# A change to a kernel

A Trainium2 kernel in raw Bass. Each change is traced through the code before it is run; then its result is given, and at the end why.

## The inputs

From the reference program:

~~~python
D_MODEL = 1024
BATCH = 1
SEQ = 256
DEPTH = 1
GRID_W = 64
CTX_LEN = 256
MLSTM_HEADS = 4
MLSTM_DH = 128
MLSTM_W = MLSTM_HEADS * MLSTM_DH
MLSTM_CHUNK = 64
QK_CONV = 3
N_GATES = 4 * MLSTM_HEADS
ATTN_HEADS = 8
KV_HEADS = 2
ATTN_DH = 64
ATTN_W = ATTN_HEADS * ATTN_DH
KV_W = KV_HEADS * ATTN_DH
GQA_GROUP = ATTN_HEADS // KV_HEADS
WINDOW = 128
ATTN_BLOCK = 128
ROPE_BASE = 10000.0
ROPE_AXIS_PAIRS = ATTN_DH // 4
MIX_W = MLSTM_W + ATTN_W
IN_SPLITS = (2 * MLSTM_W, 3 * MLSTM_W, 4 * MLSTM_W, 4 * MLSTM_W + N_GATES,
             4 * MLSTM_W + N_GATES + ATTN_W, 4 * MLSTM_W + N_GATES + ATTN_W + KV_W)
IN_COLS = 4 * MLSTM_W + N_GATES + ATTN_W + 2 * KV_W
D_FF = 2816
FFN_CONV = 3
EPS = 1e-6
DEPTH_2 = 2
N_EVEN = (DEPTH_2 + 1) // 2
N_ODD = DEPTH_2 // 2
CHUNK = 128
Q_BLOCK = 128
RET_HEADS = 8
RET_DK = 64
RET_DV = 64
RET_WIDTH = RET_HEADS * RET_DV
SSD_HEADS = 8
SSD_HEADDIM = 64
SSD_INNER = SSD_HEADS * SSD_HEADDIM
SSD_GROUPS = 2
SSD_STATE = 128
SSD_CONV = 5
def setup_inputs(seed=0):
    out = dict(first_inputs(seed))
    for name, value in second_inputs(seed + 1).items():
        if name != "x":
            out[name + "_2"] = value
    return out
def setup_inputs(seed=0):
    import zlib
    import numpy as np
    out = dict(_drawn_inputs(seed))
    spreads = {}
    factors = {'norm_mix': 8.0,
     'norm_ffn': 6.684,
     'qk_conv_b': 43.503,
     'mlstm_norm': 8.0,
     'attn_sink': 8.0,
     'ffn_conv_b': 8.0,
     'ssd_conv_b_2': 6.353,
     'ssd_d_2': 8.0,
     'ssd_norm_w_2': 7.917,
     'ret_gn_w_2': 8.0,
     'mla_q_norm_w_2': 8.0,
     'mla_kv_norm_w_2': 8.0,
     'final_norm_w_2': 7.741}
    for name, (base, spread) in spreads.items():
        noise = np.random.default_rng([zlib.crc32(name.encode()), seed]).standard_normal(out[name].shape)
        drawn = base * np.exp(spread * noise) if base else spread * noise
        out[name] = jnp.asarray(drawn.astype(out[name].dtype))
    for name, factor in factors.items():
        out[name] = (out[name] * factor).astype(out[name].dtype)
    return out
~~~

## The kernel

This version passes the check below. Parts that the changes do not touch are left out, as marked.

~~~python
from contextlib import ExitStack
import numpy as np
import concourse.bass as bass
from concourse import mybir
from concourse.alu_op_type import AluOpType as ALU
ACT = mybir.ActivationFunctionType
F32 = mybir.dt.float32
F32R = mybir.dt.float32r
AX_X = mybir.AxisListType.X
P = 128
D = 1024
KD = D // P
CTX = LAT = 256
TOK = CTX + LAT
TT = TOK // P
L0, L1 = CTX, TOK
EPS = 1e-6
NEG = -1e30
FF = 2816
KF = FF // P
SLOTS = 3
SLOT = KD * P
THIRDS = ((0, 8), (8, 15), (15, KF))
# ... lines 24 to 29 stand in the diff
LH, LN, LR, LV = 16, 64, 32, 64
LQ = LN + LR
def constant_tables():
# ... lines 33 to 36 left out
    after = np.where(s <= t, 0.0, NEG)
# ... lines 38 to 59 left out
def packed(parts):
    at, n = {}, 0
    for name, a in parts.items():
        at[name] = (n, n + a.shape[1])
# ... lines 64 to 69 left out
    def __init__(self, name, units, width, steps=1, takes=1, parts=1):
        self.name, self.units, self.width = name, units, width
        self.steps, self.takes, self.parts = steps, takes, parts
# ... lines 73 to 82 left out
def weight_phases():
# ... lines 84 to 92 left out
    out.append(Phase("qa", 4, KD * P))
    out.append(Phase("om", 4, KD * P))
# ... lines 95 to 102 stand in the diff
    out.append(Phase("ckv", 2, KD * P))
    out.append(Phase("kpe", 1, KD * P))
# ... lines 105 to 115 left out
        f.first_unit, f.first_step, f.first_taken = unit, step, taken
# ... lines 117 to 123 left out
        self.engine, self.sem, self.n = engine, sem, 0
    def then(self, instruction):
        self.n += 1
        instruction.then_inc(self.sem, 1)
        self.engine.wait_ge(self.sem, self.n)
def build(nc, dram, small_at, tables_at, layers=3):
    ph = weight_phases()
# ... lines 131 to 133 left out
    with ExitStack() as stack:
        def sb(name, shape):
            return stack.enter_context(nc.sbuf_tensor(name, shape, F32))
# ... lines 137 to 151 left out
        std = sb("std", [P, TOK])
        token_std = sb("token_std", [P, TT])
        token_inv = sb("token_inv", [P, TT])
        token_m = sb("token_m", [P, 2, 2 * MH])
        sq_sum = sb("sq_sum", [P, TOK])
        with nc.sbuf_tensor("arena", [P, ARENA], F32) as arena:
            pass
        with (nc.sbuf_tensor("hidden_hi", [P, KF, TOK], F32R) as hidden_hi,
              nc.sbuf_tensor("hidden_lo", [P, KF, TOK], F32R) as hidden_lo):
            pass
        stack.enter_context(nc.sbuf_tensor("arena_end", [P, ARENA], F32))
        with nc.sbuf_tensor("scratch", [P, 2 * KD * TOK], F32) as scratch:
            pass
        with (nc.sbuf_tensor("cq_hi", [P, 6, LAT], F32R) as cq_hi,
              nc.sbuf_tensor("cq_lo", [P, 6, LAT], F32R) as cq_lo,
              nc.sbuf_tensor("ckv_hi", [P, 2, TOK], F32R) as ckv_hi,
              nc.sbuf_tensor("ckv_lo", [P, 2, TOK], F32R) as ckv_lo):
# ... lines 169 to 174 stand in the diff
        bank += [stack.enter_context(nc.psum_tensor("bank5", [P, 512], F32))]
        cond_a = stack.enter_context(nc.psum_tensor("cond_a", [P, 1024], F32))
        bank += [cond_a[:, 0:512], cond_a[:, 512:1024]]
        silu_c = (cond_a, cond_b)
        def S(name, *dims):
            a, b = small_at[name]
            v = small[:, a:b]
            if dims:
                return v.rearrange("p (a b) -> p a b", a=dims[0])
            return v
        def tables(layer):
            at = tables_at[layer]
# ... lines 187 to 191 left out
        (C0, room0), (C1, room1), (C2, room2) = (tables(i) for i in range(3))
        ident, ones, halves = (fixed[:, i * P:(i + 1) * P] for i in range(3))
# ... lines 194 to 226 left out
        c = Carve(arena, 0, limit(1))
# ... lines 228 to 245 stand in the diff
        cq, ckv, kpe = c(6, LAT), c(2, TOK), c(TOK)
# ... lines 247 to 250 left out
        names = [
# ... lines 252 to 257 left out
            "conv_act", "lf_in", "lf_exp", "lf_ready", "cum_ready", "cum_taken", "rows_ready",
            "rows_taken", "ml_bcast", "ml_s", "ml_arg", "ml_e", "ml_p", "ml_num", "ml_h", "ml_sq",
# ... lines 260 to 268 stand in the diff
        ada_full = [sem(f"ada_full{i}") for i in range(SLOTS)]
        all_units = [(ph[n], u) for n in run for u in range(ph[n].units)]
# ... lines 271 to 275 left out
        def part_slot(part, f, j, k=None):
# ... lines 277 to 283 left out
        def bank_of(t):
            return bank[t % BANKS]
# ... lines 286 to 290 left out
        def parts(v, i):
            return v[:, i, :] if i < 2 else v[:, 2, (i - 2) * LAT:(i - 1) * LAT]
        def decay_bank(q):
            return (bank[3], bank[4], bank[7])[q % 3]
# ... lines 295 to 298 left out
        def _(sp):
# ... lines 300 to 341 left out
        def _(pe):
# ... lines 343 to 369 left out
            def linear(name, t0, t1, K=KD, hi=None, lo=None, M=P, gate=None):
                f = ph[name]
                hi, lo = (h_hi, h_lo) if hi is None else (hi, lo)
                n, parts = t1 - t0, f.parts
# ... lines 374 to 381 left out
                if gate and parts == 1:
                    first = min(BANKS, f.units)
                    for k in range(K):
                        gate(k)
                        for u in range(first):
# ... lines 387 to 390 left out
                            if k == K - 1:
                                last.then_inc(s["steps"], 1)
                for u in range(first, f.units):
                    pe.wait_ge(s["split"], f.first_unit + u + 1)
# ... lines 395 to 397 left out
                    if gate and u < parts > 1:
                        for k in range(k0, k1):
                            gate(k)
                            last = unit(u, k0, k1, (k,))
# ... lines 402 to 408 stand in the diff
                halves = name == "va_gates"
                for u in range(0, f.units, pair):
                    pe.wait_ge(s["split"], f.first_unit + u + pair)
# ... lines 412 to 422 left out
                    for i in range(TT):
# ... lines 424 to 428 left out
                        for k in range(K):
                            if gate and u == 0 and i == 0:
                                gate(k)
# ... lines 432 to 437 stand in the diff
                    for n, i in enumerate(order):
                        col = (d * TT + i) * heads
                        out = b[:, col:col + heads]
                        for e in range(n):
                            pe.matmul(out, ones, src[:, order[e], off[d]:off[d] + heads],
                                      start=(e == 0), stop=False)
                        last = pe.matmul(out, C("upto" if d == 0 else "since"),
                                         src[:, i, off[d]:off[d] + heads], start=(n == 0), stop=True)
                return last
            def gate_sums():
                pe.wait_ge(s["lf_ready"], 1)
# ... lines 449 to 506 left out
            def attention(m, a0, heads, q, k, v):
# ... lines 508 to 533 left out
                for a in range(count):
# ... lines 535 to 537 left out
                    if a % 2 and a > 2:
# ... lines 539 to 608 stand in the diff
                        pe.wait_ge(s["sd_p"], 4)
# ... lines 610 to 612 left out
                    for i in range(2, TT):
                        last = pe.matmul(bank[2][:, (i - 2) * LAT:(i - 1) * LAT],
# ... lines 615 to 642 stand in the diff
                    last = pe.matmul(bank[6][:, 0:LAT], ones, cq_sq(i), start=(i == 0), stop=(i == 5))
# ... lines 644 to 648 left out
            def ffn(n, t0, t1):
                feature_sums(t0, t1)
                linear(f"up{n}", t0, t1, gate=next_h())
                linear(f"down{n}", t0, t1, K=KF, hi=hidden_hi, lo=hidden_lo,
                       gate=lambda k: pe.wait_ge(s["hid_done"], KF * n + k + 1))
# ... lines 654 to 676 left out
            if layers == 1:
# ... lines 678 to 685 stand in the diff
            if layers == 2:
# ... lines 687 to 692 left out
            linear("uq", 0, LAT, K=6, hi=cq_hi, lo=cq_lo, M=LQ,
                   gate=lambda k: pe.wait_ge(s["lq_done"], 1))
# ... lines 695 to 716 left out
        def _(act):
            chain = Chain(act, s["scalar_order"])
            norms = [0]
            h_count = [0]
            rounded = [0]
            def round_next():
                q = rounded[0]
                rounded[0] += 1
                f, u = all_units[q]
                loaded(act, f, u)
                if q >= SLOTS:
                    f0, u0 = all_units[q - SLOTS]
                    act.wait_ge(s["steps"], f0.steps_after(u0))
                act.activation(part_slot(w_hi, f, u), raw_slot(f, u), ACT.Copy).then_inc(s["rounded"], 1)
            def phase(name, job=None, more=True):
                f = ph[name]
                for u in range(f.units):
                    q = f.first_unit + u + AHEAD
                    if q < len(all_units) and (more or u + AHEAD < f.units) and rounded[0] <= q:
                        round_next()
                    if job:
                        job(u)
# ... lines 739 to 768 left out
            def softplus_part(ready, x):
                act.wait_ge(s["lf_in"], ready)
                chain.then(act.activation(x, x, ACT.Exp))
                act.activation(x, x, ACT.Ln, bias=1.0).then_inc(s["lf_exp"], 1)
# ... lines 773 to 902 left out
            def silu_xbc(u):
                if u == 13:
                    act.wait_ge(s["taken"], ph["in1"].first_taken + 8)
                    act.wait_ge(s["steps"], ph["in1"].first_step + 12)
                    for q in range(4):
                        act.dma_start(swap_r[32 * q:32 * q + 32, :, :],
                                      t1[32 * (q ^ 1):32 * (q ^ 1) + 32, 0:8, L0:L1]).then_inc(s["swap_done"], 16)
                if 14 <= u < 22:
                    act.wait_ge(s["taken"], ph["in1"].first_taken + u - 5)
                    act.activation(t1[:, u - 6, :], t1[:, u - 6, :], ACT.Silu).then_inc(s["gn_act"], 1)
                if u >= 16:
                    act.wait_ge(s["taken"], ph["in1"].first_taken + u + 1)
                    act.activation(t1[:, u, :], conv1[:, u % 2, :], ACT.Silu).then_inc(s["conv_act"], 1)
# ... lines 916 to 961 stand in the diff
            shift_h(1, 1, True)
# ... lines 963 to 997 left out
        def _(pool):
            done = [0]
            def lows(stop):
                for q in range(done[0], stop):
                    f, u = all_units[q]
                    pool.wait_ge(s["rounded"], q + 1)
                    pool.tensor_tensor(part_slot(w_lo, f, u), raw_slot(f, u), part_slot(w_hi, f, u).bitcast(F32),
                                       ALU.subtract).then_inc(s["split"], 1)
                done[0] = stop
# ... lines 1007 to 1028 stand in the diff
            chain = Chain(dve, s["vector_order"])
            then = chain.then
            norms = [0]
            h_count = [0]
            def copy(out, in_):
                return dve.tensor_scalar(out, in_, 1.0, None, ALU.mult)
            def low(out, x, hi):
                return dve.tensor_tensor(out, x, hi.bitcast(F32), ALU.subtract)
            def product_in(f, u):
                dve.wait_ge(s["steps"], f.first_step + u + 1)
# ... lines 1039 to 1105 left out
                def lower(k):
                    dve.wait_ge(s["h_round"], h_count[0] + k + 1)
                    for a, b, m in sides:
                        last = dve.scalar_tensor_tensor(out=h_lo[:, k, a:b], in0=work[:, k % 3, a:b],
                                                        scalar=mod[:, n % 2, 24 * which + k, m:m + 1],
                                                        in1=h_hi[:, k, a:b].bitcast(F32),
                                                        op0=ALU.add, op1=ALU.subtract)
                    last.then_inc(s["h_split"], 1)
# ... lines 1114 to 1126 left out
            def each_product(name, body, start=0, stop=None):
                f = ph[name]
                takes = int(f.takes)
                for u in range(start, stop or f.units):
                    for i in range(takes):
                        product_in(f, u * takes + i)
                        body(u * takes + i, bank_of(f.first_taken + u * takes + i)).then_inc(s["taken"], 1)
                    carried(f, u)
            def taken(name):
                dve.wait_ge(s["taken"], ph[name].first_taken)
# ... lines 1137 to 1338 left out
            def mixer1():
# ... lines 1340 to 1342 left out
                def convolve(p, b):
                    i = p - 16
                    if i >= 2:
                        dve.wait_ge(s["conv_act"], 8 + i - 1)
# ... lines 1347 to 1350 left out
                each_product("in1", keep, 0, 12)
# ... lines 1352 to 1357 stand in the diff
                dve.wait_ge(s["tables_in"], 32)
                lat = t1[:, 0:8, L0:L1]
                cs, sn = (C1(x).unsqueeze(1).to_broadcast([P, KD, LAT]) for x in ("cos", "sin"))
# ... lines 1361 to 1432 stand in the diff
                        gl = g[:, L0:L1].unsqueeze(1).to_broadcast([P, 2, LAT])
                        gc = g[:, 0:L0].unsqueeze(1).to_broadcast([P, 2, LAT])
# ... lines 1435 to 1478 stand in the diff
                each_product("ckv", lambda p, b: copy(ckv[:, p, :], b[:, :]))
# ... lines 1480 to 1682 left out
~~~

## The check

Each version is built for the chip and then run in the instruction-level simulator with its race detector on. The run must end, and the outputs must be finite and agree with the reference within bounds. A version can fail by a data race, a semaphore race, a deadlock, NaN or inf, wrong values, a read of memory that it has not written, or a refusal by the build. The simulator fills memory that was never written with NaN and refuses most reads of bytes that still belong to an earlier tile. The race detector takes semaphore waits and drains, with what follows from them, as order. Queue order serves between TensorE's matmuls and transposes, except in the row-tile case below; on another engine it does not order a compute instruction's write after an earlier compute instruction's read, whatever the distance. It also counts as data races, when nothing orders them, two engines on one PSUM bank and 32-partition quadrant, reads included; two matmuls from different row tiles of one tiling mode into one bank and quadrant; and two Pool instructions in which different Q7 cores both read or both write the same 16 partitions, the cores being counted from each operand's start partition. A wait on an engine's compute instruction covers its earlier compute instructions. Most reads of SBUF or PSUM bytes last written under another tensor's name are refused, padding included.

## Change 1, to the kernel above

~~~diff
--- before.py
+++ after.py
@@ -24,6 +24,7 @@
 BANKS = 3
 ARENA = KF * 2 * TOK
 AHEAD = 2
+SPARE = 2944
 MH, MD = 4, 128
 AH, AD = 8, 64
 RH = 8
@@ -95,8 +96,8 @@
     out.append(Phase("out0", 8, KD * P))
     ffn(0)
     out.append(Phase("in1", 24, KD * P))
+    out.append(Phase("dt", 1, KD * 16, TT, TT))
     out.append(Phase("vr", 4, KD * P, 2, 2))
-    out.append(Phase("dt", 1, KD * 16, TT, TT))
     out.append(Phase("out1", 8, KD * P))
     ffn(1)
     out.append(Phase("cq", 6, KD * P))
@@ -169,6 +170,7 @@
             pass
         h_hi, h_lo = sbr("h_hi", [P, KD, TOK]), sbr("h_lo", [P, KD, TOK])
         work = sb("work", [P, 3, TOK])
+        spare = sb("spare", [P, SPARE])
         bank = [stack.enter_context(nc.psum_tensor(f"bank{i}", [P, 512], F32)) for i in range(3)]
         cond_b = stack.enter_context(nc.psum_tensor("cond_b", [P, 1024], F32))
         bank += [cond_b[:, 0:512], cond_b[:, 512:1024]]
@@ -228,18 +230,19 @@
         t1 = c(24, TOK)
         vr, y1 = c(TT, 512), c(8, TOK)
         dt, log_r, nega, decay_tmp = c(TT, 16), c(16), c(16), c(16)
-        c = Carve(scratch, 0, 8192)
-        xt, grow = c(TT, 512), c(2, TOK)
-        y_sq = Carve(scratch, c.at)(4, 512)
-        c2 = Carve(t1.rearrange("p a b -> p (a b)"))
-        ea, eb, pr = ([x(3, 512) for x in (c, c2)] for _ in range(3))
-        c = Carve(scratch, 0, 7680)
-        ra, rb, rp = ([c(*n), c(*n)] for n in ((3, 512), (2, LAT), (3, 512)))
         swap_r = y1[:, 0:4, :].rearrange("p a (b t) -> p (a b) t", b=2)
         conv1 = y1[:, 4:6, :]
-        c = Carve(scratch, 3072 + 3 * 3 * 512, 8192)
-        dtmp, la = c(TT, 16), c(TT, 16)
+        c = Carve(spare, 0, SPARE)
+        xt, dtmp, la, log_dt = c(TT, 512), c(TT, 16), c(TT, 16), c(TT, 16)
         gs, ngs = c(2, TT, RH), c(2, TT, RH)
+        grow = work[:, 0:2, :]
+        c = Carve(scratch, 0, 8192)
+        ra = [c(3, 512) for _ in range(5)]
+        rb = [y1[:, 4 + q, :].rearrange("p (a b) -> p a b", a=2) for q in range(3)]
+        ea = [ra[3], ra[4], ra[0], ra[1]]
+        c = Carve(t1.rearrange("p a b -> p (a b)"))
+        eb = [c(3, 512), c(3, 512)]
+        y_sq = vr
         c = Carve(arena, 0, limit(2))
         qh, kh, vl = c(LH, LAT), c(LH, TOK), c(TT, 1024)
         att2 = attention_memory(Carve(arena, c.at, limit(2)))
@@ -260,9 +263,9 @@
             "ml_sum", "ml_std", "ml_inv", "ml_spread", "ml_gate", "ml_y", "rope_ready",
             "att_s", "att_m", "att_e", "att_p", "att_t", "att_pt", "att_o", "att_y",
             "up_conv", "up_act", "hid_done",
-            "swap_done", "rt_sum", "sd_dt", "rt_s", "rt_arg", "rt_e", "rt_p", "rt_o", "rt_y",
-            "gn_mid", "gn_inv", "gn_in", "gn_sum", "gn_std", "gn_act", "gn_done", "sd_t", "sd_tt", "sd_b", "sd_s",
-            "sd_arg", "sd_e", "sd_p", "sd_o", "sd_y", "sn_in", "sn_sum", "sn_std",
+            "swap_done", "log_ready", "rt_sum", "sd_sum", "rt_s", "rt_e", "rt_p", "rt_o", "rt_y",
+            "gn_mid", "gn_inv", "gn_in", "gn_sum", "gn_std", "gn_act", "gn_done", "dt_ready", "dt_log", "sd_t", "sd_tt", "sd_b", "sd_s",
+            "sd_arg", "sd_e", "sd_p", "sd_o", "sd_y", "sn_in", "sn_sq", "sn_acc", "sn_sum", "sn_std", "sn_inv", "sn_spread",
             "lq_in", "lq_sum", "lq_std", "lq_done", "kpe_in", "kpe_done"]
         s = {n: sem(n) for n in names}
         full = [sem(f"slot_full{i}") for i in range(SLOTS)]
@@ -402,7 +405,7 @@
                     else:
                         last = unit(u, k0, k1, range(k0, k1))
                     last.then_inc(s["steps"], 1)
-            def token_linear(name, K=KD, hi=None, lo=None, gate=None):
+            def token_linear(name, K=KD, hi=None, lo=None, gate=None, after=None):
                 f = ph[name]
                 hi, lo = (h_hi, h_lo) if hi is None else (hi, lo)
                 pair = 2 if f.steps == 2 else 1
@@ -432,6 +435,8 @@
                             last = three(out, hi[:, k, i * P:(i + 1) * P], lo[:, k, i * P:(i + 1) * P],
                                          w_h[k], w_l[k], k == 0, k == K - 1)
                         last.then_inc(s["steps"], 1)
+                    if after:
+                        after(u)
             def cumulate(src, off, heads, b, C):
                 for d in range(2):
                     order = (0, 1, 2, 3) if d == 0 else (1, 0, 3, 2)
@@ -539,70 +544,66 @@
                         values(a // 2 - 1)
                 values(heads - 1)
             def mixer1():
-                def ret_scores(h):
-                    t, p0, b = h // 2, 64 * (h % 2), 3 * (h % 2)
-                    if h >= 2:
-                        pe.wait_ge(s["rt_p"], h - 1)
+                def ret_scores(p):
+                    if p:
+                        pe.wait_ge(s["rt_p"], 2 * p)
                     for i in range(2):
-                        pe.matmul(bank[b + i][:, :], t1[p0:p0 + 64, 4 + t, i * P:(i + 1) * P],
-                                  t1[p0:p0 + 64, t, :], start=True, stop=True)
+                        for e in range(2):
+                            r = slice(64 * e, 64 * e + 64)
+                            pe.matmul(bank[3 * e + i][:, :], t1[r, 4 + p, i * P:(i + 1) * P], t1[r, p, :],
+                                      start=True, stop=True)
                     for i in range(2, TT):
-                        last = pe.matmul(bank[b + 2][:, (i - 2) * LAT:(i - 1) * LAT],
-                                         t1[p0:p0 + 64, 4 + t, i * P:(i + 1) * P],
-                                         t1[p0:p0 + 64, t, L0:L1], start=True, stop=True)
+                        for e in range(2):
+                            r = slice(64 * e, 64 * e + 64)
+                            last = pe.matmul(bank[3 * e + 2][:, (i - 2) * LAT:(i - 1) * LAT],
+                                             t1[r, 4 + p, i * P:(i + 1) * P], t1[r, p, L0:L1], start=True, stop=True)
                     last.then_inc(s["rt_s"], 1)
-                def weighted(h, v, ready, taken, out, done, pr):
-                    t, p0 = h // 2, 64 * (h % 2)
-                    pe.wait_ge(ready, h + 1)
-                    if t >= 2 and h % 2 == 0:
-                        pe.wait_ge(taken, t - 1)
-                    b = bank[out + t % 2]
+                def weighted(p, v, ready, taken, out, done, probs):
+                    pe.wait_ge(ready, 2 * p + 2)
+                    if p >= 2:
+                        pe.wait_ge(taken, p - 1)
+                    b = bank[out + p % 2]
                     for i in range(TT):
-                        lat = i >= 2
-                        last = pe.matmul(b[p0:p0 + 64, L0 if lat else 0:L1], v[:, i, h * 64:(h + 1) * 64],
-                                         pr[h % 2][:, 2, (i - 2) * LAT:(i - 1) * LAT] if lat else pr[h % 2][:, i, :],
-                                         start=(i == 0), stop=(i == TT - 1))
+                        for e in range(2):
+                            h = 2 * p + e
+                            q = probs[h % len(probs)]
+                            lat = i >= 2
+                            last = pe.matmul(b[64 * e:64 * e + 64, L0 if lat else 0:L1], v[:, i, h * 64:(h + 1) * 64],
+                                             q[:, 2, (i - 2) * LAT:(i - 1) * LAT] if lat else q[:, i, :],
+                                             start=(i == 0), stop=(i == TT - 1))
                     last.then_inc(done, 1)
+                def spread(q):
+                    h, d = divmod(q, 2)
+                    if q >= 3:
+                        pe.wait_ge(s["sd_e"], q - 2)
+                    pe.matmul(decay_bank(q)[:, :], ident[0:RH, h:h + 1].to_broadcast([RH, P]), grow[0:RH, d, :],
+                              start=True, stop=True).then_inc(s["sd_b"], 1)
                 pe.wait_ge(s["rope_ready"], 2)
                 pe.wait_ge(s["taken"], ph["out1"].first_taken)
                 ret_scores(0)
-                for h in range(RH):
-                    if h + 1 < RH:
-                        ret_scores(h + 1)
-                    weighted(h, vr, s["rt_p"], s["rt_y"], 6, s["rt_o"], rp)
-                def turn_xs(i):
-                    for j in range(4):
-                        last = pe.transpose(bank[5 + i % 2][:, j * P:(j + 1) * P], t1[:, 16 + j, i * P:(i + 1) * P],
-                                            ident)
-                    last.then_inc(s["sd_t"], 1)
+                for p in range(RH // 2):
+                    if p + 1 < RH // 2:
+                        ret_scores(p + 1)
+                    weighted(p, vr, s["rt_p"], s["rt_y"], 6, s["rt_o"], ra)
+                pe.wait_ge(s["rows_taken"], 2)
+                spread(0)
+                spread(1)
                 pe.wait_ge(s["rt_y"], 4)
+                spread(2)
                 for i in range(4):
-                    pe.matmul(bank[i][:, :], C1("half_mean"), y1[:, i, :], start=True, stop=True)\
+                    pe.matmul(bank[(0, 1, 2, 5)[i]][:, :], C1("half_mean"), y1[:, i, :], start=True, stop=True)\
                       .then_inc(s["gn_sum"], 1)
-                pe.wait_ge(s["conv_act"], 8 + 8)
-                turn_xs(0)
-                turn_xs(1)
-                pe.wait_ge(s["lf_ready"], 2)
-                cumulate(la, (0, 8), RH, bank[7], C1).then_inc(s["cum_ready"], 1)
                 for i in range(4):
                     pe.wait_ge(s["gn_in"], i + 1)
-                    last = pe.matmul(bank[4][32 * i:32 * i + 32, :], C1("half_mean")[:, ::4], y_sq[:, i, :],
+                    last = pe.matmul(bank[6][32 * i:32 * i + 32, :], C1("half_mean")[:, ::4], y_sq[:, i, :],
                                      start=True, stop=True)
                 last.then_inc(s["gn_sum"], 1)
-                for i in range(2, TT):
-                    pe.wait_ge(s["sd_tt"], i - 1)
-                    turn_xs(i)
+                spread(3)
                 pe.wait_ge(s["gn_inv"], 1)
                 for i in range(4):
-                    pe.matmul(bank[i][:, :], halves[32 * i:32 * i + 32, :], std[32 * i:32 * i + 32, :],
+                    pe.matmul(bank[(0, 1, 2, 5)[i]][:, :], halves[32 * i:32 * i + 32, :], std[32 * i:32 * i + 32, :],
                               start=True, stop=True).then_inc(s["gn_sum"], 1)
-                pe.wait_ge(s["cum_taken"], 2)
-                pe.wait_ge(s["sd_tt"], TT)
-                for d in range(2):
-                    for i in range(TT):
-                        last = pe.matmul(bank[5 + d][0:RH, i * P:(i + 1) * P], gs[:, d, i, :], ident,
-                                         start=True, stop=True)
-                last.then_inc(s["rows_ready"], 1)
+                spread(4)
                 pe.wait_ge(s["gn_done"], 1)
                 def ssd_scores(g):
                     if g:
@@ -615,28 +616,43 @@
                                          t1[:, 20 + g, i * P:(i + 1) * P], t1[:, 22 + g, L0:L1],
                                          start=True, stop=True)
                     last.then_inc(s["sd_s"], 1)
-                def spread(q):
-                    h, d = divmod(q, 2)
-                    if q >= 3:
-                        pe.wait_ge(s["sd_e"], q - 2)
-                    pe.matmul(decay_bank(q)[:, :], ident[0:RH, h:h + 1].to_broadcast([RH, P]), grow[0:RH, d, :],
-                              start=True, stop=True).then_inc(s["sd_b"], 1)
                 ssd_scores(0)
-                pe.wait_ge(s["rows_taken"], 2)
-                for q in range(5):
-                    spread(q)
-                for h in range(RH):
-                    if h + 3 <= RH:
-                        spread(2 * h + 5)
-                    weighted(h, xt, s["sd_p"], s["sd_y"], 5, s["sd_o"], pr)
-                    if h + 4 <= RH:
-                        spread(2 * h + 6)
-                    if h == 3:
+                for p in range(RH // 2):
+                    for q in range(4 * p + 5, min(4 * p + 9, 2 * RH)):
+                        spread(q)
+                    weighted(p, xt, s["sd_p"], s["sd_y"], 5, s["sd_o"], ea)
+                    if p == 1:
                         ssd_scores(1)
-                for i in range(4):
-                    pe.wait_ge(s["sn_in"], i + 1)
-                    last = pe.matmul(bank[7][:, :], ones, y_sq[:, i, :], start=(i == 0), stop=(i == 3))
+                pe.wait_ge(s["sn_acc"], 4)
+                for i in range(TT):
+                    last = pe.matmul(bank[5][:, i:i + 1], y_sq[:, 0, i * P:(i + 1) * P], ones[:, 0:1],
+                                     start=True, stop=True)
                 last.then_inc(s["sn_sum"], 1)
+                pe.wait_ge(s["sn_inv"], 1)
+                for i in range(TT):
+                    last = pe.matmul(bank[5][:, i * P:(i + 1) * P], token_inv[:, i:i + 1].to_broadcast([P, P]), ident,
+                                     start=True, stop=True)
+                last.then_inc(s["sn_spread"], 1)
+            def ssd_prepare(u):
+                if u == 0:
+                    pe.wait_ge(s["conv_act"], 8 + 8)
+                    for i in range(TT):
+                        if i >= 2:
+                            pe.wait_ge(s["sd_tt"], i - 1)
+                        for j in range(4):
+                            last = pe.transpose(bank[5 + i % 2][:, j * P:(j + 1) * P],
+                                                t1[:, 16 + j, i * P:(i + 1) * P], ident)
+                        last.then_inc(s["sd_t"], 1)
+                    pe.wait_ge(s["lf_ready"], 2)
+                    cumulate(la, (0, 8), RH, bank[7], C1).then_inc(s["cum_ready"], 1)
+                else:
+                    pe.wait_ge(s["cum_taken"], 2)
+                    pe.wait_ge(s["sd_tt"], TT)
+                    for d in range(2):
+                        for i in range(TT):
+                            last = pe.matmul(bank[5 + d][0:RH, i * P:(i + 1) * P], gs[:, d, i, :], ident,
+                                             start=True, stop=True)
+                    last.then_inc(s["rows_ready"], 1)
             def latent_norms():
                 for i in range(6):
                     pe.wait_ge(s["lq_in"], i + 1)
@@ -678,8 +694,8 @@
                 return
             feature_sums(0, TOK)
             linear("in1", 0, TOK, gate=next_h())
-            token_linear("vr")
             token_linear("dt")
+            token_linear("vr", after=ssd_prepare)
             mixer1()
             linear("out1", 0, TOK, gate=next_h())
             ffn(1, 0, TOK)
@@ -916,46 +932,63 @@
             softplus_part(2, decay_tmp)
             act.activation(nega, S("a_log"), ACT.Exp).then_inc(s["lf_exp"], 1)
             phase("in1", silu_xbc)
-            phase("vr")
+            def keep_xs(i):
+                act.wait_ge(s["sd_t"], i + 1)
+                act.activation(xt[:, i, :], bank[5 + i % 2][:, :], ACT.Copy).then_inc(s["sd_tt"], 1)
             phase("dt")
+            softplus_part(3, dtmp)
+            act.wait_ge(s["dt_ready"], 1)
+            act.activation(log_dt, log_dt, ACT.Ln).then_inc(s["dt_log"], 1)
+            def ssd_prepare(u):
+                if u == 1:
+                    for i in range(TT):
+                        keep_xs(i)
+            phase("vr", ssd_prepare)
+            act.wait_ge(s["log_ready"], 1)
+            round_next()
+            def ret_decays(h):
+                if h >= 5:
+                    act.wait_ge(s["rt_o"], (h - 5) // 2 + 1)
+                if h >= 3:
+                    act.wait_ge(s["rt_sum"], h - 2)
+                a = ra[h % 5]
+                fwd, bwd = log_r[:, h:h + 1], log_r[:, RH + h:RH + h + 1]
+                act.activation(a[:, 0:2, 0:LAT], C1("dist_f", 2), ACT.Exp, scale=fwd)
+                act.activation(a[:, 2, :], C1("dist_b"), ACT.Exp, scale=bwd)
+                act.activation(a[:, 0:2, L0:L1], C1("far_f", 2), ACT.Exp, scale=fwd)
+                act.activation(rb[h % 3], C1("far_b", 2), ACT.Exp, scale=bwd).then_inc(s["rt_e"], 1)
+            act.wait_ge(s["steps"], ph["vr"].first_step + 8)
+            act.wait_ge(s["conv_act"], 16)
             for h in range(RH):
-                act.wait_ge(s["rt_arg"], h + 1)
-                a, b = ra[h % 2], rb[h % 2]
-                act.activation(a[:, 0:2, 0:LAT], a[:, 2, :].rearrange("p (a b) -> p a b", a=2), ACT.Exp)
-                for d, dst in ((0, a[:, 0:2, L0:L1]), (1, b)):
-                    last = act.activation(dst, C1("far_f" if d == 0 else "far_b", 2), ACT.Exp,
-                                          scale=log_r[:, d * RH + h:d * RH + h + 1])
-                last.then_inc(s["rt_e"], 1)
-            softplus_part(3, dtmp)
+                ret_decays(h)
+            def ssd_decays(q):
+                h, d = divmod(q, 2)
+                e = ea[h % 4] if d == 0 else eb[h % 2]
+                act.wait_ge(s["sd_arg"], q + 1)
+                far = decay_bank(q)[:, L0:L1]
+                for i in range(2):
+                    act.activation(e[:, i, 0:L0], e[:, i, 0:L0], ACT.Exp, bias=ngs[:, d, i, h:h + 1])
+                    act.activation(e[:, i, L0:L1], far, ACT.Exp, bias=ngs[:, d, i, h:h + 1])
+                for i in range(2, TT):
+                    part = e[:, 2, (i - 2) * LAT:(i - 1) * LAT]
+                    last = act.activation(part, part, ACT.Exp, bias=ngs[:, d, i, h:h + 1])
+                last.then_inc(s["sd_e"], 1)
+            ssd_decays(0)
+            ssd_decays(1)
             for i in range(4):
                 act.wait_ge(s["gn_mid"], i + 1)
                 act.activation(y_sq[:, i, :], y1[:, i, :], ACT.Square).then_inc(s["gn_in"], 1)
-            def keep_xs(i):
-                act.wait_ge(s["sd_t"], i + 1)
-                act.activation(xt[:, i, :], bank[5 + i % 2][:, :], ACT.Copy).then_inc(s["sd_tt"], 1)
-            keep_xs(0)
-            keep_xs(1)
             act.wait_ge(s["gn_sum"], 5)
-            act.activation(std[:, :], bank[4][:, :], ACT.Sqrt, bias=EPS).then_inc(s["gn_std"], 1)
-            for i in range(2, TT):
-                keep_xs(i)
-            for h in range(RH):
-                for d, e in ((0, ea[h % 2]), (1, eb[h % 2])):
-                    act.wait_ge(s["sd_arg"], 2 * h + d + 1)
-                    far = decay_bank(2 * h + d)[:, L0:L1]
-                    for i in range(2):
-                        act.activation(e[:, i, 0:L0], e[:, i, 0:L0], ACT.Exp, bias=ngs[:, d, i, h:h + 1])
-                        act.activation(e[:, i, L0:L1], far, ACT.Exp, bias=ngs[:, d, i, h:h + 1])
-                    for i in range(2, TT):
-                        part = e[:, 2, (i - 2) * LAT:(i - 1) * LAT]
-                        last = act.activation(part, part, ACT.Exp, bias=ngs[:, d, i, h:h + 1])
-                    last.then_inc(s["sd_e"], 1)
+            act.activation(std[:, :], bank[6][:, :], ACT.Sqrt, bias=EPS).then_inc(s["gn_std"], 1)
+            for q in range(2, 2 * RH):
+                ssd_decays(q)
             act.wait_ge(s["sn_sum"], 1)
-            act.activation(std[:, :], bank[7][:, :], ACT.Sqrt, scale=1.0 / 512, bias=EPS).then_inc(s["sn_std"], 1)
+            act.activation(token_std[:, :], bank[5][:, 0:TT], ACT.Sqrt, scale=1.0 / 512, bias=EPS)\
+               .then_inc(s["sn_std"], 1)
+            act.wait_ge(s["sd_o"], 4)
             round_h(lambda k: y1[:, k, :], 0, TOK)
             act.wait_ge(s["sd_y"], 4)
             silu_cond(2)
-            round_next()
             out_and_squares("out1", 0, TOK)
             rms_std(0, TOK)
             round_next()
@@ -1007,22 +1040,30 @@
             if layers == 1:
                 lows(len(all_units))
                 return
-            lows(ph["out1"].first_unit + AHEAD)
+            lows(ph["out1"].first_unit + AHEAD + 1)
             for h in range(RH):
                 pool.wait_ge(s["rt_e"], h + 1)
-                far = ra[h % 2][:, 0:2, L0:L1]
-                pool.tensor_tensor(far, far, rb[h % 2], ALU.add).then_inc(s["rt_sum"], 1)
+                near, far = ra[h % 5][:, 0:2, 0:LAT], ra[h % 5][:, 0:2, L0:L1]
+                pool.tensor_tensor(near, near, ra[h % 5][:, 2, :].rearrange("p (a b) -> p a b", a=2), ALU.mult)
+                pool.tensor_tensor(far, far, rb[h % 3], ALU.add).then_inc(s["rt_sum"], 1)
+            def square_sum(i):
+                pool.wait_ge(s["sn_in"], i + 1)
+                y = y1[:, 4 + i, :]
+                if i:
+                    pool.tensor_tensor(y_sq[:, i, :], y, y, ALU.mult).then_inc(s["sn_sq"], 1)
+                    pool.wait_ge(s["sn_sq"], i)
+                    pool.wait_ge(s["sn_acc"], i)
+                    pool.tensor_tensor(y_sq[:, 0, :], y_sq[:, 0, :], y_sq[:, i, :], ALU.add).then_inc(s["sn_acc"], 1)
+                else:
+                    pool.tensor_tensor(y_sq[:, 0, :], y, y, ALU.mult).then_inc(s["sn_acc"], 1)
             for h in range(RH):
-                pool.wait_ge(s["sd_e"], 2 * h + 1)
-                for i in range(TT):
-                    part = parts(ea[h % 2], i)
-                    weight = dt[:, i, h:h + 1].to_broadcast(list(part.shape))
-                    last = pool.tensor_tensor(part, part, weight, ALU.mult)
-                last.then_inc(s["sd_dt"], 1)
-            for k in range(KD):
-                pool.wait_ge(s["h_round"], 3 * KD + k + 1)
-                pool.tensor_tensor(h_lo[:, k, :], y1[:, k, :], h_hi[:, k, :].bitcast(F32),
-                                   ALU.subtract).then_inc(s["h_split"], 1)
+                pool.wait_ge(s["sd_e"], 2 * h + 2)
+                for i in range(3):
+                    last = pool.tensor_tensor(ea[h % 4][:, i, :], ea[h % 4][:, i, :], eb[h % 2][:, i, :], ALU.add)
+                last.then_inc(s["sd_sum"], 1)
+                if h in (4, 6):
+                    square_sum(h // 2 - 2)
+            square_sum(2)
             lows(len(all_units))
         @block.vector
         def _(dve):
@@ -1352,6 +1393,7 @@
                 dve.wait_ge(s["lf_exp"], 2)
                 then(dve.scalar_tensor_tensor(out=log_r, in0=lg, scalar=0.0, in1=decay_tmp, op0=ALU.min,
                                               op1=ALU.subtract))
+                dve.nop().then_inc(s["log_ready"], 1)
                 each_product("in1", keep, 12, 16)
                 each_product("in1", convolve, 16)
                 dve.wait_ge(s["swap_done"], 64)
@@ -1361,72 +1403,59 @@
                 dve.tensor_tensor(swap_r, swap_r, sn, ALU.mult)
                 then(dve.tensor_tensor(lat, lat, cs, ALU.mult))
                 dve.tensor_tensor(lat, lat, swap_r, ALU.add).then_inc(s["rope_ready"], 1)
-                each_product("vr", lambda p, b: copy(vr[:, p % TT, p // TT * 256:(p // TT + 1) * 256], b[:, 0:256]))
                 each_product("dt", lambda p, b: dve.tensor_tensor(dt[:, p, :], b[:, 0:16], S("dt_bias"), ALU.add))
-                taken("out1")
+                taken("vr")
                 minus_abs(dtmp, dt)
                 dve.wait_ge(s["rope_ready"], 2)
-                def ret_arguments(h):
-                    if h >= 2:
-                        dve.wait_ge(s["rt_p"], h - 1)
-                    arg = ra[h % 2][:, 2, :]
-                    then(dve.tensor_scalar(arg, C1("dist_b"), log_r[:, RH + h:RH + h + 1], None, ALU.mult))
-                    dve.scalar_tensor_tensor(out=arg, in0=C1("dist_f"), scalar=log_r[:, h:h + 1], in1=arg,
-                                             op0=ALU.mult, op1=ALU.add).then_inc(s["rt_arg"], 1)
-                ret_arguments(0)
-                for h in range(RH):
-                    if h + 1 < RH:
-                        ret_arguments(h + 1)
-                    a, q = ra[h % 2], rp[h % 2]
-                    dve.wait_ge(s["rt_sum"], h + 1)
-                    dve.wait_ge(s["rt_s"], h + 1)
-                    if h >= 2:
-                        dve.wait_ge(s["rt_o"], h - 1)
-                    sb0 = 3 * (h % 2)
-                    for i in range(2):
-                        dve.scalar_tensor_tensor(out=q[:, i, :], in0=bank[sb0 + i][:, :], scalar=0.125,
-                                                 in1=a[:, i, :], op0=ALU.mult, op1=ALU.mult)
-                    dve.scalar_tensor_tensor(
-                        out=q[:, 2, :].rearrange("p (a b) -> p a b", a=2),
-                        in0=bank[sb0 + 2][:, :].rearrange("p (a b) -> p a b", a=2), scalar=0.125,
-                        in1=a[:, 0:2, 0:LAT], op0=ALU.mult, op1=ALU.mult).then_inc(s["rt_p"], 1)
-                    if h % 2 and h > 1:
-                        dve.wait_ge(s["rt_o"], h - 1)
-                        copy(y1[:, h // 2 - 1, :], bank[6 + (h // 2 - 1) % 2][:, :]).then_inc(s["rt_y"], 1)
-                dve.wait_ge(s["rt_o"], RH)
-                copy(y1[:, 3, :], bank[7][:, :]).then_inc(s["rt_y"], 1)
-                dve.wait_ge(s["rt_y"], 4)
+                def keep_vr(p, b):
+                    return copy(vr[:, p % TT, p // TT * 256:(p // TT + 1) * 256], b[:, 0:256])
+                f = ph["vr"]
+                def vr_products(a, e):
+                    for p in range(a, e):
+                        product_in(f, p)
+                        keep_vr(p, bank_of(f.first_taken + p)).then_inc(s["taken"], 1)
+                vr_products(0, 1)
                 dve.wait_ge(s["lf_exp"], 4)
                 then(dve.scalar_tensor_tensor(out=dt, in0=dt, scalar=0.0, in1=dtmp, op0=ALU.max, op1=ALU.add))
+                dve.tensor_scalar(log_dt, dt, 1e-37, None, ALU.max).then_inc(s["dt_ready"], 1)
                 dve.scalar_tensor_tensor(out=la, in0=dt, scalar=-1.0,
                                          in1=nega.unsqueeze(1).to_broadcast([P, TT, 16]),
                                          op0=ALU.mult, op1=ALU.mult).then_inc(s["lf_ready"], 1)
-                for i in range(4):
-                    dve.wait_ge(s["gn_sum"], i + 1)
-                    dve.tensor_tensor(y1[:, i, :], y1[:, i, :], bank[i][:, :], ALU.subtract)\
-                       .then_inc(s["gn_mid"], 1)
+                vr_products(1, 4)
                 dve.wait_ge(s["cum_ready"], 2)
+                dve.wait_ge(s["dt_log"], 1)
                 cum = bank[7][:, 0:2 * TT * RH].rearrange("p (d i h) -> p d i h", d=2, i=TT)
-                dve.tensor_scalar(ngs, cum, -1.0, None, ALU.mult)
+                dve.tensor_tensor(ngs, log_dt.rearrange("p i (d h) -> p d i h", d=2), cum, ALU.subtract)
                 copy(gs, cum).then_inc(s["cum_taken"], 1)
-                dve.wait_ge(s["gn_std"], 1)
-                dve.reciprocal(std[:, :], std[:, :]).then_inc(s["gn_inv"], 1)
-                for i in range(4):
-                    dve.wait_ge(s["gn_sum"], 6 + i)
-                    last = dve.scalar_tensor_tensor(out=y_sq[:, i, :], in0=bank[i][:, :],
-                                                    scalar=S("gn_w")[:, i:i + 1], in1=y1[:, i, :],
-                                                    op0=ALU.mult, op1=ALU.mult)
-                then(last)
-                dve.wait_ge(s["gn_act"], 8)
-                dve.tensor_tensor(y1[:, 0:4, :], y_sq, t1[:, 8:12, :], ALU.mult).then_inc(s["gn_done"], 1)
-                dve.wait_ge(s["gn_done"], 1)
+                vr_products(4, 8)
                 dve.wait_ge(s["rows_ready"], 2)
                 copy(grow[0:RH, 0, :], bank[5][0:RH, :])
                 copy(grow[0:RH, 1, :], bank[6][0:RH, :]).then_inc(s["rows_taken"], 1)
+                taken("out1")
+                def keep_ret(p):
+                    dve.wait_ge(s["rt_o"], p + 1)
+                    copy(y1[:, p, :], bank[6 + p % 2][:, :]).then_inc(s["rt_y"], 1)
+                for h in range(RH):
+                    a, b = ra[h % 5], 3 * (h % 2)
+                    dve.wait_ge(s["rt_sum"], h + 1)
+                    dve.wait_ge(s["rt_s"], h // 2 + 1)
+                    then(dve.scalar_tensor_tensor(
+                        out=a[:, 2, :].rearrange("p (a b) -> p a b", a=2),
+                        in0=bank[b + 2][:, :].rearrange("p (a b) -> p a b", a=2), scalar=0.125,
+                        in1=a[:, 0:2, 0:LAT], op0=ALU.mult, op1=ALU.mult))
+                    for i in range(2):
+                        last = dve.scalar_tensor_tensor(out=a[:, i, :], in0=bank[b + i][:, :], scalar=0.125,
+                                                        in1=a[:, i, :], op0=ALU.mult, op1=ALU.mult)
+                    last.then_inc(s["rt_p"], 1)
+                    if h % 2 and h > 1:
+                        keep_ret(h // 2 - 1)
+                keep_ret(3)
                 def decay_arguments(h):
                     if h >= 2:
-                        dve.wait_ge(s["sd_p"], h - 1)
-                    for d, e in ((0, ea[h % 2]), (1, eb[h % 2])):
+                        dve.wait_ge(s["sd_sum"], h - 1)
+                    if h >= 4:
+                        dve.wait_ge(s["sd_o"], h // 2 - 1)
+                    for d, e in ((0, ea[h % 4]), (1, eb[h % 2])):
                         dve.wait_ge(s["sd_b"], 2 * h + d + 1)
                         g = decay_bank(2 * h + d)
                         mask = C1("after" if d == 0 else "before", 2)
@@ -1435,44 +1464,68 @@
                         dve.tensor_tensor(e[:, 0:2, 0:L0], gc, mask, ALU.add)
                         dve.tensor_tensor(e[:, 2, :].rearrange("p (a b) -> p a b", a=2), gl, mask, ALU.add)\
                            .then_inc(s["sd_arg"], 1)
+                dve.wait_ge(s["rt_o"], 4)
                 decay_arguments(0)
+                dve.wait_ge(s["rt_y"], 4)
+                for i in range(4):
+                    dve.wait_ge(s["gn_sum"], i + 1)
+                    dve.tensor_tensor(y1[:, i, :], y1[:, i, :], bank[(0, 1, 2, 5)[i]][:, :], ALU.subtract)\
+                       .then_inc(s["gn_mid"], 1)
+                dve.wait_ge(s["gn_std"], 1)
+                dve.reciprocal(std[:, :], std[:, :]).then_inc(s["gn_inv"], 1)
+                decay_arguments(1)
+                dve.wait_ge(s["gn_mid"], 4)
+                for i in range(4):
+                    dve.wait_ge(s["gn_sum"], 6 + i)
+                    last = dve.scalar_tensor_tensor(out=y1[:, i, :], in0=bank[(0, 1, 2, 5)[i]][:, :],
+                                                    scalar=S("gn_w")[:, i:i + 1], in1=y1[:, i, :],
+                                                    op0=ALU.mult, op1=ALU.mult)
+                then(last)
+                dve.wait_ge(s["gn_act"], 8)
+                dve.tensor_tensor(y1[:, 0:4, :], y1[:, 0:4, :], t1[:, 8:12, :], ALU.mult).then_inc(s["gn_done"], 1)
+                def gate_ssd(p):
+                    dve.wait_ge(s["sd_o"], p + 1)
+                    y = y1[:, 4 + p, :]
+                    dve.scalar_tensor_tensor(out=y, in0=t1[:, 16 + p, :], scalar=S("ssd_d")[:, p:p + 1],
+                                             in1=bank[5 + p % 2][:, :], op0=ALU.mult, op1=ALU.add)\
+                       .then_inc(s["sd_y"], 1)
+                    dve.wait_ge(s["sd_y"], p + 1)
+                    dve.tensor_tensor(y, y, t1[:, 12 + p, :], ALU.mult).then_inc(s["sn_in"], 1)
                 for h in range(RH):
-                    if h + 1 < RH:
-                        decay_arguments(h + 1)
-                    fwd, bwd, q = ea[h % 2], eb[h % 2], pr[h % 2]
-                    dve.wait_ge(s["sd_dt"], h + 1)
-                    dve.wait_ge(s["sd_e"], 2 * h + 2)
-                    for i in range(TT):
-                        last = dve.scalar_tensor_tensor(out=parts(bwd, i), in0=parts(bwd, i),
-                                                        scalar=dt[:, i, RH + h:RH + h + 1], in1=parts(fwd, i),
-                                                        op0=ALU.mult, op1=ALU.add)
-                    then(last)
+                    q = ea[h % 4]
+                    dve.wait_ge(s["sd_sum"], h + 1)
                     dve.wait_ge(s["sd_s"], h // 4 + 1)
-                    if h >= 2:
-                        dve.wait_ge(s["sd_o"], h - 1)
                     for i in range(3):
-                        last = dve.tensor_tensor(q[:, i, :], bwd[:, i, :], bank[i][:, :], ALU.mult)
+                        last = dve.tensor_tensor(q[:, i, :], q[:, i, :], bank[i][:, :], ALU.mult)
                     last.then_inc(s["sd_p"], 1)
+                    if h + 2 < RH:
+                        decay_arguments(h + 2)
                     if h % 2 and h > 1:
-                        dve.wait_ge(s["sd_o"], h - 1)
-                        copy(y1[:, 4 + h // 2 - 1, :], bank[5 + (h // 2 - 1) % 2][:, :]).then_inc(s["sd_y"], 1)
-                dve.wait_ge(s["sd_o"], RH)
-                copy(y1[:, 7, :], bank[6][:, :]).then_inc(s["sd_y"], 1)
-                dve.wait_ge(s["sd_y"], 4)
-                for i in range(4):
-                    y = y1[:, 4 + i, :]
-                    then(dve.scalar_tensor_tensor(out=y, in0=t1[:, 16 + i, :], scalar=S("ssd_d")[:, i:i + 1],
-                                                  in1=y, op0=ALU.mult, op1=ALU.add))
-                    then(dve.tensor_tensor(y, y, t1[:, 12 + i, :], ALU.mult))
-                    dve.tensor_tensor(y_sq[:, i, :], y, y, ALU.mult).then_inc(s["sn_in"], 1)
+                        gate_ssd(h // 2 - 1)
+                for k in range(4):
+                    dve.nop().then_inc(s["h_work"], 1)
+                gate_ssd(3)
+                y = y1[:, 7, :]
+                dve.wait_ge(s["sn_in"], 4)
+                then(dve.tensor_tensor(y_sq[:, 3, :], y, y, ALU.mult))
+                dve.wait_ge(s["sn_acc"], 3)
+                dve.tensor_tensor(y_sq[:, 0, :], y_sq[:, 0, :], y_sq[:, 3, :], ALU.add).then_inc(s["sn_acc"], 1)
+                def lower(k):
+                    dve.wait_ge(s["h_round"], h_count[0] + k + 1)
+                    low(h_lo[:, k, :], y1[:, k, :], h_hi[:, k, :]).then_inc(s["h_split"], 1)
                 dve.wait_ge(s["sn_std"], 1)
-                then(dve.reciprocal(std[:, :], std[:, :]))
-                for i in range(4):
-                    dve.nop().then_inc(s["h_work"], 1)
+                dve.reciprocal(token_inv[:, :], token_std[:, :]).then_inc(s["sn_inv"], 1)
+                lower(0)
+                lower(1)
+                dve.wait_ge(s["sn_spread"], 1)
                 for i in range(4):
                     y = y1[:, 4 + i, :]
                     dve.scalar_tensor_tensor(out=y, in0=y, scalar=S("ssd_norm")[:, i:i + 1],
-                                             in1=std[:, :], op0=ALU.mult, op1=ALU.mult).then_inc(s["h_work"], 1)
+                                             in1=bank[5][:, :], op0=ALU.mult, op1=ALU.mult).then_inc(s["h_work"], 1)
+                    if i < 2:
+                        lower(2 + i)
+                for k in range(4, KD):
+                    lower(k)
                 h_count[0] += KD
             def mixer2():
                 each_product("cq", lambda p, b: copy(cq[:, p, :], b[:, 0:LAT]))
~~~

### Trace

1. Hunks in order.
 - SPARE added; Phase `dt` moves before `vr`; new SBUF tensor `spare` (2944 words).
 - `xt, dtmp, la, log_dt, gs, ngs` go to `spare`; `grow` becomes `work[:, 0:2, :]`; five `ra` buffers in scratch; `rb` on `y1` rows 4-6; `ea` on ra[3], ra[4], ra[0], ra[1]; `eb` on `t1` rows 0-5; `y_sq = vr`.
 - Semaphores are exchanged (two gone, eight new). `token_linear` gains `after`.
 - PE: paired ret heads, early `spread`, gn banks (0,1,2,5) and 6, token sums in bank 5, `ssd_prepare`.
 - ACT: decays by direct Exp, `keep_xs` and an early `round_next`.
 - Pool: near product, fwd+bwd sums, squares, one more low. DVE: reordered, no `carried` in vr, lows of y1.

2. Carve sizes. `spare` holds 2048+64+64+64+64+64 = 2368 of 2944 words. `ra` takes 5·1536 = 7680 of 8192. `eb` takes 3072 words of t1, rows 0-5. The SBUF total cannot be formed, since many tensors are left out; growth is 11.5 KiB.

3. Do the vr phase and its new insertions deadlock? PE works on pairs, so `after` sees u=0 and u=2. For u=0 it makes steps 0-3; step 3 reuses product 0's bank, which `vr_products(0, 1)` frees. DVE then waits `lf_exp` 4: the counts are softplus 1, 2, nega 3, softplus 4. ACT's fourth needs only `lf_in` 3, from `minus_abs` after dt. Both vr units of the first pair are rounded by then, the second at `phase("dt")`, q = dt+2. `dt_ready` comes after, then ACT's Ln, then `phase("vr", ...)`. At u=1 ACT needs vr unit 0's steps, already done, then copies xt; PE's transposes i=2,3 wait `sd_tt` 1,2. DVE takes products 1-3, gets `cum_ready` 2, and takes 4-7; PE step 7 needs five taken, product 4. `rows_ready` follows `cum_taken` 2 and `sd_tt` 4. No cycle.

4. Are banks 5-7 free for the early transposes? PE has passed DVE's taken count for vr product 0, which covers DVE's dt work, and `conv_act` 16 covers ACT's. DVE's `carried` is dropped for vr; its body is left out, so its effect cannot be settled here.

5. Scratch shares space with h_hi/h_lo by the allocation order. ACT waits `ph["vr"].first_step + 8` before `ret_decays`, so the last reader of h is finished. It also waits `conv_act` 16, which frees conv1 under rb[0], rb[1].

6. Ret reuse. h=5: `rt_o` (0)//2+1 = 1, heads 0,1 done, ra[0] free. h=6: 1, ra[1]. h=7: 2, ra[2]. rb at h=3 waits `rt_sum` 1, head 0. DVE overwrites `a[:, 2]` after Pool's two ops, since `rt_sum` sits on the later; `then` separates its near read from the near overwrite. The product exp·exp equals the former exponent sum.

7. Do paired scores collide across row tiles? e=0 writes banks 0-2, e=1 banks 3-5. `ret_scores(p)` waits `rt_p` 2p, all earlier readers. `weighted` has two column tiles in one bank, each with its own start at i=0; has_written clears per bank and quadrant by the Trainium skill's PSUM page, so they stay apart. For p=2 `rt_y` 1 frees bank 6.

8. gn part. spread(0), (1) go to banks 3, 4 after `rt_p` 8; spread(2) to bank 7 after `rt_y` 4. DVE does decay_arguments(0), then subtracts; ACT does ssd_decays 0 and 1, then squares; `gn_sum` 5 in bank 6. DVE then runs decay_arguments(1), needing sd_b 4: spread(3) waits only `sd_e` 1. PE then waits `gn_inv`, already raised. Spreading rows of std goes to four banks, one row tile each. `gn_sum` 6 orders the y1 overwrite after ACT's and PE's reads.

9. SSD loop. spread(5), (6) wait `sd_e` 3, 4, from decay_arguments(1). spread(7) waits `sd_e` 5, from decay_arguments(2), which needs sd_b 5, 6 and `sd_sum` 1: available. Middle: spread(11) needs `sd_e` 9, decay_arguments(4), which needs `sd_o` 1: weighted(0) was issued before. Last: spread(15) needs `sd_e` 13, decay_arguments(6), with `sd_o` 2. eb reuse is closed by `sd_sum` h-1, ea reuse by `sd_o` h//2-1. Weighted(2) in bank 5 waits `sd_y` 1, now raised by the op that reads that bank.

10. log_dt replaces the dt weights: `ngs = log_dt - cum`, with "p i (d h)" matching columns h and RH+h. The clamp 1e-37 is a normal fp32. Masked entries stay near -1e30 and give 0.

11. Pool squares. At h=4 it wants `sn_in` 1, from gate_ssd(0) at DVE h=3; at h=6 `sn_in` 2, from h=5; square_sum(2) wants 3, from h=7. None precedes a sum that DVE needs for it. `sn_acc` goes 1, 2, 3 by Pool, and DVE adds 4 after waiting 3. In-place y1 scaling follows that wait.

12. Do the four `nop` increments expose unfinished y1 rows 0-3? gate_ssd(2) just before waits `sd_y` 3, a completion on DVE that covers the gn product. Rounding also waits `sd_o` 4, so h_hi may overwrite ea. DVE's `lower` waits `h_round`, with h_count in place of Pool's 3·KD; the later norms of the passing code need the same base, so it is 24. `lower(0)`, `(1)` need only rounds 1, 2, fed by nops.

13. Token sums: [tokens,1] columns in bank 5 after `sn_acc` 4, which covers gate_ssd(2)'s read of the bank. ACT's Sqrt, then `sn_inv`, then the broadcast of `token_inv` against ident gives out[m, n] = inv[n], the layout DVE multiplies by. No step-0 write occurs.

14. Early weights: Pool's `lows(out1 + 3)` needs ACT's extra `round_next`, waiting for vr unit 3. ACT's guard `rounded[0] <= q` skips the repeat. `log_ready` is a nop after a `then` wait, so it is a true completion. SP's loader is left out.

15. Weighing: no printed line shows a fault. The riskiest accesses are the scratch buffers over h, closed by `first_step + 8` on entry and `sd_o` 4 on exit. What remains is unseen: `carried`, the SBUF total, SP's order. The forecast is that it passes.

Verdict before the run: it passes the check (chance of passing: 75 in 100).

### Result

The version failed with a data race.

~~~text
PsumBankConflict: PSUM bank conflict (core 0): DVE READ(bank5) and the earlier PE WRITE(bank5) both use PSUM bank 5, partitions 0-31, and nothing orders them: the earlier instruction is PE instruction #3684 and engine DVE is only synchronized with PE instructions through #3676.
Prior Instruction I-5040 :  PE Matmult out=[dt.float32@bank5_set+256:[[512, 128], [1, 256]]] in=[dt.float32@arena_set+1442048:[[22528, 64], [1, 256]], dt.float32@arena_set+1444224:[[22528, 64], [1, 128]]] start_tensor_calc=True stop_tensor_calc=True tile_size=(64, 128) tile_position=(64, 0)  update:S[rt_s]++1
Current Instruction I-14610 : DVE TensorScalarPtr wait:S[rows_ready]>=2 out=[dt.float32@work_set:[[1536, 8], [1, 512]]] in=[dt.float32@bank5_set:[[512, 8], [1, 512]], 1] op0=AluOpType.mult reverse0=False op1=AluOpType.bypass reverse1=False apply_transpose=False is_tensor_scalar_addr=False is_scalar_tensor_tensor=False is_tensor_tensor_scan=False negate_second_output=False 
~~~

## Trying a fix

The DVE instruction is `copy(grow[0:RH, 0, :], bank[5][0:RH, :])`, waiting `rows_ready` 2, which covers PE through #3676. The PE write is #3684, eight matmuls later. Its row tile (64, 0), offset 256 and `rt_s` update make it the last matmul of `ret_scores(0)`: e = 1, i = 3, `bank[3 * e + 2]`, bank 5. The paired heads made the first call reach bank 5. Before it PE waits only `rope_ready` 2 and `taken` at `out1`, and DVE reaches that count in `vr_products(4, 8)`, before copying the rows. The `rows_taken` wait stands after all retention heads. The scores need that order before their first bank 5 write. Moving the wait there supplies it and still orders `grow` before `spread(0)`; bank 6's first `weighted` also follows it.

~~~diff
--- before.py
+++ after.py
@@ -581,4 +581,5 @@
                 pe.wait_ge(s["rope_ready"], 2)
                 pe.wait_ge(s["taken"], ph["out1"].first_taken)
+                pe.wait_ge(s["rows_taken"], 2)
                 ret_scores(0)
                 for p in range(RH // 2):
@@ -586,5 +587,4 @@
                         ret_scores(p + 1)
                     weighted(p, vr, s["rt_p"], s["rt_y"], 6, s["rt_o"], ra)
-                pe.wait_ge(s["rows_taken"], 2)
                 spread(0)
                 spread(1)
~~~

The increment of `rows_taken` sits on DVE's later row copy, so it covers the bank 5 read too. PE raised `rows_ready` inside the vr phase, before the moved wait, and DVE needs nothing from retention to make the copies, so no cycle arises. Counts and space stay as they are. The risk left is a second fault that this one hid: the dropped `carried` in vr, or a reused buffer in the SSD part. A pass is more likely than not. Chance of passing: 77 in 100.

The patched version passed the check.

The pass confirms that the moved wait orders the bank 5 copy before the scores; the patched version was not run on a chip. It cures the fault and gives up the overlap of the first scores in other banks with the copies; a wait inside `ret_scores`, before its first bank 5 write, would keep that. Pairing the heads did not set the fault off: the former `ret_scores(1)` also wrote bank 5 without an `rt_p` wait. The earlier row sums did.

## Why change 1 failed

The rule comes from the message and the Trainium skill's PSUM page: two engines on one bank and quadrant need an order between them, even when one only reads. What a chip risks here is a bank collision, or scores in `grow` in place of the row sums.

The former kernel made the row sums after all the ret work. The next write to bank 5 there, `weighted` with `sd_p`, followed the copies.

The trace in hindsight. Step 7 is where it went wrong: it says "`ret_scores(p)` waits `rt_p` 2p, all earlier readers". The code has `if p:`, so p=0 waits for no `rt_p`. For p of 1 and more the wait does cover the copies, because the DVE raises `rt_p` after them. Step 7 had itself listed banks 3-5 for e=1.

Step 4 asked whether banks 5-7 were free for the transposes, but no step asked who still reads bank 5 once the row sums are in it. Step 3 followed `rows_ready` only for deadlock.

Setting the DVE's order, down to `taken("out1")`, beside the PE's entry waits would have shown the gap. The other counts rechecked, such as 2368 words in `spare` and the `sd_e` and `sd_o` values, hold. Step 15's "no printed line shows a fault" is false, and the accesses it called riskiest were not the ones that failed. The left-out parts it feared did not fail the patched version.

To carry over. When a change moves a PSUM result ahead of another stage that uses the same bank and quadrant, compare that stage's first write, including the trip with no loop wait, with the last reader of the moved result. A count raised before the read does not cover it.
